# A change to a kernel

A Trainium2 kernel in raw Bass. Each change is traced through the code before it is run; then its result is given, and at the end why.

## The inputs

From the reference program:

~~~python
D_MODEL = 1024
BATCH = 1
SEQ = 256
DEPTH = 2
CHUNK = 64
GDN_HEADS = 4
GDN_DK = 128
GDN_DV = 128
CONV_WIDTH = 4
SWA_HEADS = 8
SWA_KV_HEADS = 2
SWA_DH = 64
SWA_WINDOW = 128
SWA_ROT_DIM = SWA_DH // 4
ROPE_THETA = 500000.0
RET_HEADS = 4
RET_DK = 256
RET_DV = 512
RET_THETA = 10000.0
FFN_DENSE = 2816
N_EXPERTS = 8
TOP_K = 2
FFN_EXPERT = 3584
ALPHA = (2.0 * DEPTH) ** 0.25
BETA = (8.0 * DEPTH) ** -0.25
LN_EPS = 1e-5
NORM_EPS = 1e-6
MASK_VALUE = -1e30
A_QK = GDN_HEADS * GDN_DK
A_V = GDN_HEADS * GDN_DV
B_Q = SWA_HEADS * SWA_DH
B_KV = SWA_KV_HEADS * SWA_DH
EVEN_WIDTHS = (2 * A_QK + A_V, A_V, GDN_HEADS, GDN_HEADS, B_Q, B_KV, B_KV)
EVEN_PROJ = 2 * A_QK + 2 * A_V + 2 * GDN_HEADS + B_Q + 2 * B_KV
D_MIX_EVEN = A_V + B_Q
RET_QK = RET_HEADS * RET_DK
RET_V = RET_HEADS * RET_DV
ODD_WIDTHS = (RET_QK, RET_QK, RET_V, RET_V)
ODD_PROJ = 2 * RET_QK + 2 * RET_V
kernel_name = "hybrid_gdn_swa_retention_moe_block"
~~~

The reference program's inputs, by name, type and shape:

~~~text
x: float32 [1, 256, 1024]
c: float32 [1, 1024]
positions: int32 [1, 256]
cond_w: float32 [2, 1024, 6144]
cond_b: float32 [2, 6144]
ln_w: float32 [2, 2, 1024]
ln_b: float32 [2, 2, 1024]
ev_w_in: float32 [1, 1024, 2824]
ev_conv_w: float32 [1, 4, 1536]
ev_a_log: float32 [1, 4]
ev_dt_bias: float32 [1, 4]
ev_gdn_norm_w: float32 [1, 128]
ev_sinks: float32 [1, 8]
ev_w_out: float32 [1, 1024, 1024]
ffn_w_up: float32 [1, 1024, 5632]
ffn_w_down: float32 [1, 2816, 1024]
od_w_in: float32 [1, 1024, 6144]
od_gn_w: float32 [1, 2048]
od_w_out: float32 [1, 2048, 1024]
moe_w_router: float32 [1, 1024, 8]
moe_b_router: float32 [1, 8]
moe_w_up: float32 [1, 8, 1024, 7168]
moe_w_down: float32 [1, 8, 3584, 1024]
~~~

## The kernel

This version passes the check below. Parts that the changes do not touch are left out, as marked.

~~~python
from contextlib import ExitStack
import numpy as np
import concourse.bass as bass
from concourse import mybir
ALU = mybir.AluOpType
ACT = mybir.ActivationFunctionType
AX = mybir.AxisListType
F32 = mybir.dt.float32
F32R = mybir.dt.float32r
I32 = mybir.dt.int32
P = 128
D = 1024
SEQ = 256
NT = SEQ // P
KC = D // P
# ... lines 16 to 21 left out
SH, SKV, SD = 8, 2, 64
SG = SH // SKV
SROT = SD // 8
RH, RK, RV = 4, 256, 512
# ... lines 26 to 82 left out
    for key in plan:
# ... lines 84 to 90 left out
    return at, count
BY_TILE = (0, 2, 1, 3)
# ... lines 93 to 115 stand in the diff
        return j % 2 == 1 or unit[1] == 0
    return False
def unit_parts(key):
    return 2 if key == ("ffn_down", 5) else 4
def pe_order():
# ... lines 121 to 130 left out
    for l in range(1, N_LEVELS):
# ... lines 132 to 135 left out
        o += [("cond_rows", 1)] if l == ROWS_LEVEL else []
        o += [("cond", 0, u) for u in LEVEL_COND.get(l, ())]
    o += [("u", t) for t in range(NT)] + [("w", t) for t in range(NT)]
# ... lines 139 to 167 stand in the diff
N_UP = 2 * N_PAIRS
N_DOWN = FFE // P // 4
# ... lines 170 to 190 left out
class Steps:
    def __init__(self, eng, sem):
        self.eng, self.sem, self.n, self.base = eng, sem, 0, None
    def do(self, ins):
        ins.then_inc(self.sem, 1)
        self.n += 1
        return self.n
    def wait(self, n=None):
        n = self.n if n is None else n
        self.eng.wait_ge(self.sem, n if self.base is None else self.base + n)
    def then(self, ins):
        self.do(ins)
# ... lines 203 to 214 stand in the diff
          ev_gdn_norm_w, ev_sinks, ev_w_out, ffn_w_up, ffn_w_down, od_w_in, od_gn_w, od_w_out,
          moe_w_router, moe_b_router, moe_w_up, moe_w_down, consts, slots, out):
# ... lines 217 to 222 left out
    with ExitStack() as ctx:
        def sb(name, shape, dt=F32):
            return ctx.enter_context(nc.sbuf_tensor(name, shape, dt))
        S = {n: ctx.enter_context(nc.semaphore(n)) for n in SEMS}
# ... lines 227 to 231 left out
        ring = sb("ring", [P, RING * UNIT])
        xs = sb("xs", [P, NT, D])
# ... lines 234 to 239 stand in the diff
        for k in early:
            cpart[k] = cst[:, off:off + widths[k]]
            off += widths[k]
        ident, ones = cpart["ident"], cpart["ones"]
# ... lines 244 to 331 left out
        cT, eps_n, eps_ln = tiny(KC), tiny(1), tiny(1)
# ... lines 333 to 371 left out
        TWO_PARTS = ("ffn_up", "od_qk")
        units, landed, last_in, before = {}, [0] * RING, [None] * RING, {}
        for i, k in enumerate(stream_units()):
            landed[i % RING] += 32 if k[0] in TWO_PARTS else 16
# ... lines 376 to 383 stand in the diff
            if k[0] != "cond":
                for j in range(unit_parts(k)):
                    part_no[(*k, j)] = len(split_order)
                    if j < unit_parts(k) - 1:
# ... lines 388 to 391 left out
        for k in split_order:
            sem = "w_lo_pool" if by_pool(k[:-1], k[-1]) else "w_lo"
# ... lines 394 to 400 stand in the diff
                for sem, count in marks.items():
                    eng.wait_ge(S[sem], count)
        def part_read(eng, key):
# ... lines 404 to 406 left out
            elif unit in partial:
                eng.wait_ge(S["down_units"], partial.index(unit) + 1)
# ... lines 409 to 416 left out
        def slot_part(eng, key):
            _, w = weights(eng, *key[:-1])
# ... lines 419 to 427 left out
        def weights(eng, *key):
            s, count = units[key]
            eng.wait_ge(weights_in[s], count)
            return s, ring[:, s * UNIT:(s + 1) * UNIT]
# ... lines 432 to 436 left out
        def filled(eng, *key):
            b, n = fills[key]
            eng.wait_ge(bank_full[b], n + 1)
            return banks[b], bank_free[b]
# ... lines 441 to 484 left out
        def _(sp):
# ... lines 486 to 509 left out
            def load(s, views):
# ... lines 511 to 513 left out
                for i, view in enumerate(views):
# ... lines 515 to 518 left out
                    sp.dma_start(part, view).then_inc(weights_in[s], 16)
            sp.dma_start(c_row, c[0].rearrange("(k p) -> k p", p=P)).then_inc(S["c_in"], 16)
            sp.dma_start(cst[:, 0:2 * P], consts[:, 0:2 * P]).then_inc(S["ident_in"], 16)
            sp.dma_start(bias_rows[0:96], cond_b.rearrange("l (r q) -> (l r) q", q=P)).then_inc(S["bias_in"], 16)
            for key in stream_units():
                s, _ = units[key]
# ... lines 525 to 542 left out
            def slot_rows(first):
                sp.dma_start(tok, slots[bass.ds(first, P)]).then_inc(S["rows_in"], 16)
            def next_rows(it):
                sp.wait_ge(S["tok_hi"], it * 2 + 2)
# ... lines 547 to 550 left out
            for a in range(RING, N_UNITS + 1):
                split(sp, "w_lo", 0, 2 * (a - RING) + 2)
                expert_unit(a // N_UNITS, a % N_UNITS, a)
                if a == 2 * RING:
                    sp.wait_ge(S["slots_in"], 16 * 2 * NT)
# ... lines 556 to 562 left out
            def over_item(it):
                e = sp.value_load(over_int[0:1, bass.ds(it - NE, 1)], min_val=0, max_val=NE - 1)
                for a in range(N_UNITS):
                    split(sp, "w_lo", it, 2 * (a - RING) + 2)
                    expert_unit(e, a, a)
                    if a == 2 * RING:
# ... lines 569 to 575 stand in the diff
        def _(pe):
            mm = nc.tensor.matmul
            pe.wait_ge(S["ident_in"], 16)
            pe.wait_ge(S["c_act"], 1)
            bank, full = to_fill(pe, "cT")
            nc.tensor.transpose(bank[:, 0:KC], c_row, ident[0:KC, 0:KC]).then_inc(full, 1)
            rows_next = [0]
            def cond_rows(n=1):
                for l, u in cond_order[rows_next[0]:rows_next[0] + n]:
                    b = BATCH_OF[l, u]
                    bank, full = to_fill(pe, "cond_rows", b) if (l, u) == COND_BATCHES[b][0] else (banks[ROWS_BANK], None)
                    _, w = weights(pe, "cond", l, u)
                    w = w.rearrange("p (k n) -> p k n", k=KC)
                    col = N_COND * l + u
                    for k in range(KC):
                        j = k % 4
                        last = mm(bank[32 * j:32 * j + 32, :], zc[:, k, 31 - col:63 - col], w[:, k],
                                  start=(l, u) == COND_BATCHES[b][0] and k < 4, stop=False)
                    last.then_inc(S["cond_used"], 1)
                    if (l, u) == COND_BATCHES[b][-1]:
                        for j in range(4):
                            last = mm(bank[32 * j:32 * j + 2 * N_COND, j * P:(j + 1) * P], ident[0:96, j:96:4],
                                      bias_rows[0:96], start=False, stop=True)
                        last.then_inc(bank_full[ROWS_BANK], 1)
# ... lines 600 to 610 stand in the diff
                return mm(bank, lhs[0], rhs[0], start=False, stop=stop)
            def turn(stage, waits, order=(0, 1, 2, 3)):
                for i in order:
# ... lines 614 to 620 left out
            def h_ready(n):
                return lambda half, t: pe.wait_ge(S["h_ready"], 4 * n + (2 * t + half if n else 2 * half + t) + 1)
# ... lines 623 to 662 left out
            nc.tensor.transpose(bank[:, 0:48], conv_rows, ident[0:48, 0:48]).then_inc(full, 1)
# ... lines 664 to 684 left out
            pe.wait_ge(S["squared"], 1)
# ... lines 686 to 691 left out
            for t in range(NT):
                bank, full = to_fill(pe, "g_row", t)
                mm(bank[:], ones, g_rhs[:, GH * t:GH * t + GH], start=True, stop=True).then_inc(full, 1)
            cond_rows()
            for i in range(4):
                pe.wait_ge(S["l2_diag"], i // 2 + 1)
                bank, full = to_fill(pe, "l2_row", i)
                mm(bank[:], ones, norm[:, 512 * i:512 * i + 512], start=True, stop=True).then_inc(full, 1)
            pe.wait_ge(S["b_rhs"], 1)
            for t in range(NT):
                bank, full = to_fill(pe, "b_row", t)
                mm(bank[:], ones, b_rhs[:, GH * t:GH * t + GH], start=True, stop=True).then_inc(full, 1)
            cond_rows()
            bank, full = to_fill(pe, "g_after")
            mm(bank[:, 0:NTH], cpart["after"], g_tok, start=True, stop=True).then_inc(full, 1)
# ... lines 707 to 716 left out
            for name, other in (("kk", lambda t, h: kbT[:, GH * t + h]), ("qk", qT)):
                for t in range(NT):
                    if name == "kk":
                        taken(pe, "b_row", t)
                    bank, full = to_fill(pe, name, t)
# ... lines 722 to 728 stand in the diff
                for h in range(GH):
                    last = nc.tensor.transpose(bank[:, h * P:(h + 1) * P], Y[:, GH * t + h], ident)
                last.then_inc(full, 1)
            pe.wait_ge(S["rope_done"], 2)
            for t in range(NT):
                bank, full = to_fill(pe, "att_T", t)
                for g in range(SG):
                    last = nc.tensor.transpose(
                        bank[:, g * P:(g + 1) * P],
                        att_qk[:, t, 2 * g:2 * g + 2].rearrange("p h d -> p (h d)"), ident)
                last.then_inc(full, 1)
            bank, full = to_fill(pe, "att_T", 2)
            for t in range(NT):
# ... lines 742 to 748 stand in the diff
                for h in range(GH):
                    n = GH * t + h
                    last = mm(bank[:, h * P:(h + 1) * P], lhs[:, n], rhs[:, n], start=True, stop=True)
# ... lines 752 to 763 left out
            for l in range(1, N_LEVELS):
                for t in range(NT):
# ... lines 766 to 769 left out
                        taken(pe, "xax", l - 1, t)
# ... lines 771 to 784 stand in the diff
                taken(pe, "v_tok", t)
                taken(pe, "yay", N_LEVELS - 1, t)
                products(("u", t), Y, vb)
# ... lines 788 to 794 stand in the diff
                    bank, full = to_fill(pe, "prob_T", b, v)
# ... lines 796 to 802 stand in the diff
                    for v in range(SKV):
# ... lines 804 to 816 left out
            for n in range(4):
# ... lines 818 to 825 left out
                if n < 3:
                    v_ready(pe, n)
                    bank, full = to_fill(pe, "kv", n)
                    for h in range(GH):
# ... lines 830 to 837 stand in the diff
                taken(pe, "kv", 2 * t)
                taken(pe, "qk", t)
                bank, full = to_fill(pe, "go", t)
                for h in range(GH):
                    for c_ in range(2):
                        n, rows = 2 * t + c_, slice(CHUNK * c_, CHUNK * c_ + CHUNK)
                        if n:
                            mm(bank[rows, h * P:(h + 1) * P], qdT[:, GH * t + h, rows], state[:, n, h],
                               start=True, stop=False)
# ... lines 847 to 853 stand in the diff
            turn(2, h_ready(1), BY_TILE)
            def down(kind, lhs, n_units, n_chunks, between):
                outs = {(t, h): to_fill(pe, kind, t, h) for t in range(NT) for h in range(2)}
                for i in range(n_units):
                    between(i)
                    parts = unit_parts((kind, i))
                    steps = [(j, t) for j in range(parts) for t in range(NT)]
# ... lines 861 to 876 left out
            def ffn_turn(u):
# ... lines 878 to 880 left out
                for j in range(2):
                    for t in range(NT):
                        last = nc.tensor.transpose(bank[:, (2 * j + t) * P:(2 * j + t + 1) * P],
                                                   ff_a[:, u % 2, t, j * P:(j + 1) * P], ident)
# ... lines 885 to 899 stand in the diff
            def weighted_values(g):
                taken(pe, "ret_s", g)
                for t in range(NT):
                    taken(pe, "od_v", g, t)
# ... lines 904 to 909 left out
            def turn_rows(g):
                for t in range(NT):
                    pe.wait_ge(S["ret_y"], 2 * g + t + 1)
                    bank, full = to_fill(pe, "ret_yT", g, t)
                    for a in range(4):
                        last = nc.tensor.transpose(bank[:, a * P:(a + 1) * P], r_y[:, t, a * P:(a + 1) * P], ident)
# ... lines 916 to 926 stand in the diff
                    for a in range(4):
                        last = nc.tensor.transpose(bank[:, a * P:(a + 1) * P],
# ... lines 929 to 934 stand in the diff
                for j, q0 in ((0, 0), (1, P)):
                    for a in range(2):
                        last = mm(bank[:, j * SEQ:j * SEQ + SEQ - q0], r_qT[:, 2 + a, j * P:(j + 1) * P],
# ... lines 938 to 948 left out
            down("od_out", (yT_hi, yT_lo), 4, RH * RV // P, od_between)
# ... lines 950 to 955 stand in the diff
            mask = [mask2[:, t] for t in range(NT)]
            mm(bank[:, 0:NE], strict, mask[0], start=True, stop=True)
            mm(bank[:, NE:2 * NE], strict, mask[1], start=True, stop=False)
            mm(bank[:, NE:2 * NE], ones, mask[0], start=False, stop=True)
            mm(bank[:, 2 * NE:3 * NE], ones, mask[0], start=True, stop=False)
            mm(bank[:, 2 * NE:3 * NE], ones, mask[1], start=False, stop=True).then_inc(full, 1)
# ... lines 962 to 977 left out
            def item(it, last_one=False):
# ... lines 979 to 1000 left out
                for i in range(N_DOWN):
                    item_taken(pe, it, "act_T", i)
                    for half in range(2):
# ... lines 1004 to 1012 left out
                        if half == 0:
                            last.then_inc(S["piece_used"], 1)
                            if i == 0:
                                act_turn(N_PAIRS - 1)
                                if last_one:
# ... lines 1018 to 1020 left out
                                    last.then_inc(S["hot_turned"], 1)
# ... lines 1022 to 1032 left out
            def finish(it):
                finishing(pe, "hot_taken", it, 1, 1)
                for t in range(NT):
                    for h in range(2):
                        item_taken(pe, it, "down", h)
                        mm(banks[BACK_BANKS[t][h]][:], hot_T[:, t], ye[:, h], start=True, stop=True) \
                            .then_inc(S["back_full"], 1)
# ... lines 1040 to 1050 left out
        def _(act):
# ... lines 1052 to 1055 left out
            act.dma_start(xs[:], x[0].rearrange("(t p) d -> p t d", p=P)).then_inc(S["x_in"], 16)
# ... lines 1057 to 1060 left out
            f(c_row, c_row, ACT.Silu).then_inc(S["c_act"], 1)
            def cond(l, u):
                if l == 1:
                    if u < 10:
                        act.wait_ge(S["h_ready"], 8)
                    else:
                        act.wait_ge(S["ln_done"], 4)
# ... lines 1068 to 1073 stand in the diff
                f(to, src, func, scale=scale).then_inc(free, 1)
            def turned(stage, order=(0, 1, 2, 3)):
                for i in order:
                    half, t = i // 2, i % 2
                    bank, _ = filled(act, "hT", stage, i)
# ... lines 1079 to 1093 left out
            def cond_kept(b):
                bank, free = filled(act, "cond_rows", b)
                f(acc[:, b % 2], bank[:], ACT.Copy).then_inc(free, 1)
# ... lines 1097 to 1099 left out
            for i in range(2):
                act.wait_ge(S["angle_ready"], i + 1)
                f(trig[:, i], ang[i], ACT.Sin).then_inc(S["trig_ready"], 1)
# ... lines 1103 to 1106 left out
            act.wait_ge(S["pads_zero"], 1)
# ... lines 1108 to 1121 left out
            act.wait_ge(S["gate_in"], 2)
            f(g_a, g_a, ACT.Exp, scale=-1.0).then_inc(S["gate_exp"], 1)
            f(g_b, g_b, ACT.Exp).then_inc(S["gate_exp"], 1)
            f(alog, alog, ACT.Exp).then_inc(S["gate_exp"], 1)
            act.wait_ge(S["h_ready"], 4)
# ... lines 1127 to 1129 left out
            for name, lo in (("q_act", 0), ("k_act", GH), ("v_act", 2 * GH)):
                act.wait_ge(S["conv_done"], lo // GH + 1)
# ... lines 1132 to 1136 left out
            last.then_inc(S["squared"], 1)
            bank, free = filled(act, "l2")
            f(l2_col, bank[:, 0:2 * NTH], ACT.Sqrt, bias=eps_n).then_inc(free, 1)
            for t in range(NT):
                bank, _ = filled(act, "g_row", t)
# ... lines 1142 to 1182 left out
            def normalise(stage):
                for t in range(NT):
                    act.wait_ge(S["resid_var"], NT * stage + t + 1)
                    f(rstd[:, t:t + 1], aggr[:, t, 1:2], ACT.Sqrt, bias=eps_ln).then_inc(S["resid_rstd"], 1)
                    act.wait_ge(S["norm_in"], NT * stage + t + 1)
# ... lines 1188 to 1194 stand in the diff
            normalise(0)
            turned(2, BY_TILE)
            for i in range(FILLS):
                act.dma_start(slots[i * SEQ:(i + 1) * SEQ], x[0]).then_inc(S["slots_out"], 16)
            def ffn_turned(u):
                bank, _ = filled(act, "ffn_T", u)
                f(ffT_hi[:, 2 * u:2 * u + 2], bank[:].rearrange("p (j s) -> p j s", j=2), ACT.Copy) \
                    .then_inc(S["rows_hi"], 1)
            for u in range(FFN // 256):
                split_ahead("ffn_up", u)
                for t in range(NT):
                    if u >= 2:
# ... lines 1207 to 1219 stand in the diff
            normalise(1)
            turned(3, BY_TILE)
            def turned_rows(g):
                for t in range(NT):
                    bank, _ = filled(act, "ret_yT", g, t)
# ... lines 1225 to 1232 stand in the diff
                for t in range(NT):
# ... lines 1234 to 1239 stand in the diff
                for t in range(NT):
# ... lines 1241 to 1246 stand in the diff
                split_ahead("od_out", i)
                if i == 0:
# ... lines 1249 to 1254 left out
            turned(4, BY_TILE)
            for half in range(2):
# ... lines 1257 to 1262 stand in the diff
                bank, _ = filled(act, "rows_T", half)
                f(heT_hi[:, 4 * half:4 * half + 4], heads(bank), ACT.Copy).then_inc(S["tok_hi"], 1)
# ... lines 1265 to 1271 left out
            def weigh():
                act.wait_ge(S["weighed_by"], 1)
                for t in range(NT):
# ... lines 1275 to 1277 left out
                    last.then_inc(S["weighed"], 1)
            def item(it, first=False, earlier=None):
# ... lines 1280 to 1288 left out
                for u in range(N_UNITS):
                    if u == RESULT_UNIT + 2 and earlier is not None:
                        result(earlier)
                    if u in (RESULT_UNIT + 2, RESULT_UNIT + 4) and not first and it == LAST_ITEM:
                        t = (u - RESULT_UNIT - 2) // 2
                        f(xs[:, t], xs[:, t], ACT.Copy, scale=ALPHA).then_inc(S["scaled"], 1)
# ... lines 1295 to 1299 left out
                    if 2 <= u <= N_UP and u % 2 == 0:
                        bank, _ = item_filled(act, it, "act_T", u // 2 - 1)
                        f(eT_hi[:, 2 * u - 4:2 * u], heads(bank), ACT.Copy).then_inc(S["act_hi"], 1)
                    if u == N_UP + 1:
                        if last:
                            finishing(act, "hot_turned", it, 1, 1)
                            f(hot_T, banks[HOT_BANK][:, 0:NT * P].rearrange("p (t j) -> p t j", t=NT), ACT.Copy) \
                                .then_inc(S["hot_taken"], 1)
                        for half in range(2):
                            bank, _ = item_filled(act, it, "rows_T", half)
# ... lines 1310 to 1316 left out
        def _(dve):
            V = Steps(dve, S["dve_step"])
            tt, ts, stt = nc.vector.tensor_tensor, nc.vector.tensor_scalar, nc.vector.scalar_tensor_tensor
# ... lines 1320 to 1323 left out
            nc.vector.memset(conv_x[:, :, 0:CONV_W - 1], 0.0).then_inc(S["pads_zero"], 1)
            V.do(nc.vector.memset(zc, 0.0))
            dve.wait_ge(S["ident_in"], 16)
            V.do(tt(cond_row, ident[:, 0:2 * N_COND], ident[:, 32:32 + 2 * N_COND], ALU.add))
            for j in (64, 96):
                V.wait()
# ... lines 1330 to 1335 stand in the diff
                dve.wait_ge(S["positions_in"], 16)
# ... lines 1337 to 1339 left out
                V.wait()
# ... lines 1341 to 1344 left out
                ts(ang[0], ang[2], PI_MAX, -PI_MAX, ALU.min, ALU.max).then_inc(S["angle_ready"], 1)
# ... lines 1346 to 1348 left out
                ts(ang[1], ang[2], PI_MAX, -PI_MAX, ALU.min, ALU.max).then_inc(S["angle_ready"], 1)
            def modulate(l, shift):
                for half in range(2):
# ... lines 1352 to 1357 left out
                    V.wait()
                    for t in range(NT):
                        tt(hs[:, t, cols], hs[:, t, cols], mod[:, a:a + 512], ALU.add).then_inc(S["h_ready"], 1)
# ... lines 1361 to 1369 left out
            def split_to(end):
                for key in split_order[at[0]:end]:
                    if low_mark[key][0] != "w_lo":
                        continue
# ... lines 1374 to 1382 stand in the diff
                tt(w_lo[:, buf], at, w_hi[:, buf].bitcast(F32), ALU.subtract).then_inc(S["w_lo"], 1)
# ... lines 1384 to 1390 left out
            def residual(l, gate, key, t, halves=(0, 1)):
# ... lines 1392 to 1400 left out
                for half in halves:
# ... lines 1402 to 1404 left out
                    else:
                        V.wait()
                    V.do(stt(hs[:, t, cols], xs[:, t, cols], ALPHA, hs[:, t, cols], ALU.mult, ALU.add))
            def moments(t):
                V.wait()
                for k in range(2):
                    V.do(nc.vector.bn_stats(stats[:, t, k], hs[:, t, 512 * k:512 * k + 512]))
                V.wait()
                nc.vector.bn_aggr(aggr[:, t], stats[:, t]).then_inc(S["resid_var"], 1)
            def to_normalise(stage, t):
                dve.wait_ge(S["resid_rstd"], NT * stage + t + 1)
                V.then(nc.vector.reciprocal(rstd[:, t:t + 1], rstd[:, t:t + 1]))
                stt(shift_n[:, t:t + 1], aggr[:, t, 0:1], -1.0, rstd[:, t:t + 1], ALU.mult, ALU.mult) \
                    .then_inc(S["norm_in"], 1)
            def affine(stage, t):
                dve.wait_ge(S["ln_in"], 32 * (stage + 1))
                dve.wait_ge(S["normed"], NT * stage + t + 1)
                V.then(tt(xs[:, t], xs[:, t], ln[:, 0], ALU.mult))
                tt(xs[:, t], xs[:, t], ln[:, 1], ALU.add).then_inc(S["ln_done"], 1)
            def stage_end(stage, rest_of_residual, l, shift):
                def modulated(t):
                    a = shift * D
                    dve.wait_ge(S["mod_ready"], stage + 1)
                    dve.wait_ge(S["normed"], NT * stage + t + 1)
# ... lines 1429 to 1432 left out
                    V.wait()
                    for half in range(2):
                        cols = slice(512 * half, 512 * half + 512)
                        tt(hs[:, t, cols], hs[:, t, cols], mod[:, a + 512 * half:a + 512 * half + 512], ALU.add) \
                            .then_inc(S["h_ready"], 1)
# ... lines 1438 to 1519 left out
            col = lambda a: a[:, :, RK // 2:].unsqueeze(2).broadcast_to([P, NT, SH + SKV, SROT])
# ... lines 1521 to 1688 left out
            def head_norm(g):
                for t in range(NT):
                    bank, _ = filled(dve, "ret_y", g, t)
                    V.then(nc.vector.bn_stats(stats[:, t, 0], bank[:]))
                    nc.vector.bn_aggr(aggr[:, t], stats[:, t, 0]).then_inc(S["ret_var"], 1)
                for t in range(NT):
# ... lines 1695 to 1699 left out
                    ts(r_y[:, t], bank[:], aggr[:, t, 0:1], rstd[:, t:t + 1], ALU.subtract, ALU.mult).then_inc(free, 1)
# ... lines 1701 to 1720 left out
            for i in range(4):
                split_ahead("od_out", i)
                if i == 0:
# ... lines 1724 to 1729 stand in the diff
            bank, free = filled(dve, "router")
            tt(logit, bank[:, 0:NT * NE].rearrange("p (t e) -> p t e", t=NT), over_all(rb, NT), ALU.add).then_inc(free, 1)
            taken(dve, "router")
# ... lines 1733 to 1753 left out
            V.wait()
# ... lines 1755 to 1763 left out
            V.wait()
# ... lines 1765 to 1778 left out
            V.wait()
# ... lines 1780 to 1827 left out
            def make_hot(V):
# ... lines 1829 to 1831 left out
                V.wait()
                tt(hot[:, 0], hot[:, 0], hot[:, 1], ALU.add).then_inc(S["hot_made"], 1)
            def add_back(it, t, h, to):
                cols = slice(512 * h, 512 * h + 512)
                dve.wait_ge(S["base_ready"], t + 1)
                finishing(dve, "back_full", it, 2 * t + h + 1, 2 * NT)
                return tt(to[:, t, cols], xs[:, t, cols], banks[BACK_BANKS[t][h]][:], ALU.add)
            def over_item(it):
                O = Steps(dve, S["over_step"])
                steps = 2 * NT + 1
                O.base = it * steps - NE * steps
                gated(it - 1)
                for t in range(NT):
                    for h in range(2):
                        add_back(it - 1, t, h, xs).then_inc(S["back_free"], 1)
# ... lines 1847 to 1863 left out
            to_normalise(3, 0)
# ... lines 1865 to 1870 stand in the diff
            tt = nc.gpsimd.tensor_tensor
            quad = lambda a, t: a[:, GH * t:GH * t + GH]
            G = Steps(pool, S["pool_step"])
            pool.dma_start(alog, ev_a_log.broadcast_to([P, GH])).then_inc(S["gates_in"], 16)
# ... lines 1875 to 1880 stand in the diff
                        .then_inc(S["ln_in"], 16)
# ... lines 1882 to 1891 left out
            def fold(stage, l, shift):
                pool.wait_ge(S["ln_in"], 32 * (stage + 1))
# ... lines 1894 to 1903 left out
                last.then_inc(S["mod_ready"], 1)
# ... lines 1905 to 1910 left out
            def level(l):
                for t in range(NT):
                    if l == 0:
                        pool.wait_ge(S["trig_ready"], 2)
# ... lines 1915 to 1935 left out
            pool.wait_ge(S["ln_done"], NT)
# ... lines 1937 to 1947 left out
            for h in range(RH):
# ... lines 1949 to 1956 left out
                if h == 0:
                    pool.wait_ge(S["h_ready"], 12)
# ... lines 1959 to 1967 left out
            pool.wait_ge(S["ln_done"], 3 * NT)
# ... lines 1969 to 1982 left out
            for t in range(NT):
                pool.wait_ge(S["scaled"], t + 1)
# ... lines 1985 to 2001 stand in the diff
    args = [nc.dram_tensor(n, a.shape, mybir.dt.from_np(a.dtype), kind="ExternalInput").ap() for n, a in arrays.items()]
# ... lines 2003 to 2007 left out
~~~

## The check

Each version is built for the chip and then run in the instruction-level simulator with its race detector on. The run must end, and the outputs must be finite and agree with the reference within bounds. A version can fail by a data race, a semaphore race, a deadlock, NaN or inf, wrong values, a read of memory that it has not written, or a refusal by the build. The simulator fills memory that was never written with NaN and refuses most reads of bytes that still belong to an earlier tile.

## Change 1, to the kernel above

~~~diff
--- before.py
+++ after.py
@@ -93,23 +93,35 @@
 FIRST_COND = (2, 0, 3, 1)
 ROWS_BANK = 7
 N_COND = 12
-COND_BATCHES = (tuple((0, u) for u in FIRST_COND), tuple((0, u) for u in range(4, N_COND)),
-                tuple((1, u) for u in range(N_COND)))
+COND_BATCHES = (tuple((0, u) for u in FIRST_COND), tuple((0, u) for u in range(4, 10)))
+SUM_COND = ((0, 10), (0, 11)) + tuple((1, u) for u in range(N_COND))
 BATCH_OF = {key: b for b, batch in enumerate(COND_BATCHES) for key in batch}
 ROWS_LEVEL = 1
 LEVEL_COND = {2: (4, 5), 3: (6, 7), 4: (8, 9)}
-UP_COND = {0: (0, 10), 1: (0, 11), 2: (1, 0), 3: (1, 1), 4: (1, 2), 5: (1, 3), 6: (1, 4), 7: (1, 5), 8: (1, 6), 9: (1, 7)}
-DOWN_COND = {0: (1, 8), 2: (1, 9)}
-OD_COND = {0: 10, 1: 11}
+SUM_AT = {
+    ("ffn_up", 1): 0, ("ffn_up", 3): 1, ("ffn_up", 5): 2, ("ffn_up", 7): 3, ("ffn_up", 9): 4,
+    ("ffn_down", 0): 5, ("ffn_down", 2): 6, ("ffn_down", 4): 7,
+    ("od_v", 0): 8, ("od_qk", 1): 9, ("od_g", 1): 10, ("od_v", 2): 11, ("od_qk", 3): 12, ("od_g", 3): 13,
+}
+SPREAD_AT = {
+    ("ffn_up", 4): (0,), ("ffn_up", 6): (1,), ("ffn_up", 8): (2,), ("ffn_up", 10): (3,),
+    ("ffn_down", 2): (4,), ("ffn_down", 4): (5,),
+    ("od_qk", 0): (6,), ("od_g", 0): (7,), ("od_v", 1): (8,), ("od_qk", 2): (9,), ("od_g", 2): (10,), ("od_v", 3): (11,),
+    ("router",): (12, 13),
+}
+def spread_at(*key):
+    return [SUM_COND[n] for n in SPREAD_AT.get(key, ())]
 def stream_units():
     c = lambda l, *n: [("cond", l, i) for i in n]
     e = lambda *n: [("ev_in", i) for i in n]
-    order = c(0, *FIRST_COND) + e(0, 1, 2, 5, 4, 3) + c(0, *range(4, N_COND)) + c(1, *range(N_COND))
+    order = c(0, *FIRST_COND) + e(0, 1, 2, 5, 4, 3) + c(0, *range(4, 10))
     order += [("ev_out", 0), ("ev_out", 1)]
     order += [("ffn_up", i) for i in range(FFN // 256)] + [("ffn_down", i) for i in range(6)]
     for h in range(RH):
         order += [("od_qk", h), ("od_v", h), ("od_g", h)]
     order += [("od_out", i) for i in range(4)]
+    for key, n in SUM_AT.items():
+        order.insert(order.index(key) + 1, ("cond", *SUM_COND[n]))
     return order
 def by_pool(unit, j):
     if unit[0] == "ev_in":
@@ -139,29 +151,29 @@
     o += [("prob_T", b, v) for b in range(3) for v in range(SKV)] + [("pv", t) for t in range(NT)]
     for n in range(4):
         o += ([("ws", n)] if n else []) + ([("kv", n)] if n < 3 else [])
-    o += [("go", t) for t in range(NT)] + [("cond_rows", 2)]
+    o += [("go", t) for t in range(NT)]
     o += [("hT", 1, i) for i in (2, 3, 0, 1)]
     o += [("ev_out", u, t) for u in range(2) for t in range(NT)]
     o += [("hT", 2, i) for i in BY_TILE]
     for u in range(FFN // 256):
-        o += [("ffn_up", u, t) for t in range(NT)] + ([("cond", *UP_COND[u - 1])] if u - 1 in UP_COND else [])
+        o += [("ffn_up", u, t) for t in range(NT)] + [("cond", *k) for k in spread_at("ffn_up", u)]
         o += [("ffn_T", u - 1)] if u else []
     o += [("ffn_down", t, h) for t in range(NT) for h in range(2)] + [("ffn_T", FFN // 256 - 1)]
-    o += [("cond", *key) for key in DOWN_COND.values()]
+    o += [("cond", *k) for i in range(6) for k in spread_at("ffn_down", i)]
     o += [("hT", 3, i) for i in BY_TILE]
     for h in range(RH):
-        o += [("od_qk", h, t) for t in range(NT)]
+        o += [("od_qk", h, t) for t in range(NT)] + [("cond", *k) for k in spread_at("od_qk", h)]
         if h:
-            o += [("cond", 1, OD_COND[h - 1])] if h - 1 in OD_COND else []
             o += [("ret_y", h - 1, t) for t in range(NT)]
-        o += [("od_v", h, t) for t in range(NT)] + [("ret_T", h, t) for t in range(NT)]
-        o += [("od_g", h, t) for t in range(NT)] + [("ret_s", h)]
+        o += [("od_v", h, t) for t in range(NT)] + [("cond", *k) for k in spread_at("od_v", h)]
+        o += [("ret_T", h, t) for t in range(NT)]
+        o += [("od_g", h, t) for t in range(NT)] + [("cond", *k) for k in spread_at("od_g", h)] + [("ret_s", h)]
         if h:
             o += [("ret_yT", h - 1, t) for t in range(NT)]
     o += [("od_out", t, i) for t in range(NT) for i in range(2)]
     o += [("ret_y", RH - 1, t) for t in range(NT)] + [("ret_yT", RH - 1, t) for t in range(NT)]
     o += [("hT", 4, i) for i in BY_TILE]
-    o += [("routerT",), ("router",), ("rank",)]
+    o += [("routerT",), ("router",)] + [("cond", *k) for k in spread_at("router")] + [("rank",)]
     o += [("rows_T", 0), ("rows_T", 1)]
     return o
 N_PAIRS = FFE // 512
@@ -203,12 +215,12 @@
         self.wait()
 SEMS = (
     "hot_ready consts_in ident_in positions_in x_in c_in convw_in abw_in gates_in sinks_in bias_in gdnw_in ln_in gnw_in ret_in router_in late_in "
-    "c_act pads_zero angle_ready trig_ready cond_used h_ready norm_in normed mod_ready gate_in gate_exp conv_done q_act k_act v_act squared "
+    "c_act pads_zero bias_zero sum_bias_in summed angle_ready trig_ready cond_used h_ready norm_in normed mod_ready gate_in gate_exp conv_done q_act k_act v_act squared "
     "l2_diag rope_done k_raw g_rhs b_rhs exp_row dec_exp e_col q_dec level_mask y0_ready score_sub sink_sub "
     "prob_exp sink_exp v_first ssq_ready o_rstd z_w mix_ready resid_var resid_rstd ln_done ffn_silu down_units "
     "od_rope od_gate ret_var ret_rstd ret_y route_in route_exp rank_in over_ready picks_ready slots_out slots_in rows_in w_hi w_lo w_lo_pool "
     "turn_hi rows_hi nw_hi nw_lo piece_used act_hi tok_hi picked_in0 picked_in1 out_done "
-    "weighed_by scaled weighed base_ready hot_made hot_turned hot_taken result_gated back_full back_free first_done "
+    "weighed_by scaled weighed base_ready hot_made hot_turned hot_taken result_gated back_full back_free "
     "dve_step last_step over_step pool_step"
 ).split()
 def trunk(nc, x, c, positions, cond_w, cond_b, ln_w, ln_b, ev_w_in, ev_conv_w, ev_a_log, ev_dt_bias,
@@ -234,6 +246,7 @@
         hs = sb("hs", [P, NT, D])
         mod = sb("mod", [P, 6 * D])
         acc = sb("acc", [P, 2, 512])
+        sum_bias = sb("sum_bias", [P, 512])
         ln = sb("ln", [P, 2, D])
         cst = sb("cst", [P, N_FIRST])
         cpart, off = {}, 0
@@ -376,8 +389,9 @@
             units[k] = (i % RING, landed[i % RING])
             before[k] = last_in[i % RING]
             last_in[i % RING] = k
-        cond_order = [k[1:] for k in stream_units() if k[0] == "cond"]
-        assert cond_order == [k for batch in COND_BATCHES for k in batch]
+        cond_order = [k for batch in COND_BATCHES for k in batch]
+        assert cond_order + list(SUM_COND) == [k[1:] for k in stream_units() if k[0] == "cond"]
+        stream_place = {k: i for i, k in enumerate(stream_units())}
         partial = [k for k in stream_units() if k[0] in ("ffn_down", "od_out") and (k[0], k[1] + 1) in units]
         part_no, used, split_order = {}, {}, []
         for k in stream_units():
@@ -394,7 +408,9 @@
             n_low[sem] += 1
             low_mark[k] = (sem, n_low[sem])
         def slot_read(eng, key):
-            if key[0] == "cond":
+            if key[0] == "cond" and key[1:] in SUM_COND:
+                eng.wait_ge(S["summed"], SUM_COND.index(key[1:]) + 1)
+            elif key[0] == "cond":
                 eng.wait_ge(S["cond_used"], cond_order.index(key[1:]) + 1)
             else:
                 marks = dict(low_mark[(*key, j)] for j in range(unit_parts(key)))
@@ -569,7 +585,7 @@
                         next_rows(it)
             over_loop(sp, over_count(sp), over_item)
             for t in range(NT):
-                sp.wait_ge(S["ln_done" if t else "first_done"], 3 * NT + 1 if t else 1)
+                sp.wait_ge(S["ln_done"], 3 * NT + t + 1)
                 sp.dma_start(out[0, t * P:(t + 1) * P, :], xs[:, t]).then_inc(S["out_done"], 16)
             sp.wait_ge(S["out_done"], 16 * NT)
         @block.tensor
@@ -600,11 +616,19 @@
                 rows_next[0] += n
             def cond(l, u):
                 bank, full = to_fill(pe, "cond", l, u)
+                if (l, u) in SUM_COND:
+                    n = SUM_COND.index((l, u))
+                    pe.wait_ge(S["summed"], n + 1)
+                    mm(bank[:], ones, acc[:, n % 2], start=True, stop=True).then_inc(full, 1)
+                    return
                 b = BATCH_OF[l, u]
                 taken(pe, "cond_rows", b)
                 col = N_COND * l + u
                 mm(bank[:], cond_row[:, col:col + 1].broadcast_to([P, P]), acc[:, b % 2], start=True, stop=True) \
                     .then_inc(full, 1)
+            def spread(*key):
+                for l, u in spread_at(*key):
+                    cond(l, u)
             def three(bank, lhs, rhs, start, stop):
                 mm(bank, lhs[0], rhs[1], start=start, stop=False)
                 mm(bank, lhs[1], rhs[0], start=False, stop=False)
@@ -722,7 +746,6 @@
                     for h in range(GH):
                         last = mm(bank[:, h * P:(h + 1) * P], kT(t, h), other(t, h), start=True, stop=True)
                     last.then_inc(full, 1)
-            cond_rows()
             for t in range(NT):
                 pe.wait_ge(S["y0_ready"], t + 1)
                 bank, full = to_fill(pe, "xt", t)
@@ -742,7 +765,6 @@
                 last = nc.tensor.transpose(
                     bank[:, t * P:(t + 1) * P], att_qk[:, t, SH:SH + SKV].rearrange("p h d -> p (h d)"), ident)
             last.then_inc(full, 1)
-            cond_rows()
             def products(key, lhs, rhs):
                 bank, full = to_fill(pe, *key)
                 t = key[-1]
@@ -771,14 +793,12 @@
                     products(("ax", l, t), amasks[l % 2], X)
                 if l == 1:
                     attention_scores()
-                    cond_rows()
                 for name in ("xax", "yay") if l < N_LEVELS - 1 else ("yay",):
                     for t in range(NT):
                         taken(pe, "ax", l, t)
                         if l > 1:
                             taken(pe, "yay", l - 1, t)
                         products((name, l, t), *((Y, AXs) if name == "xax" else (AXs, Y)))
-                cond_rows()
                 for u in LEVEL_COND.get(l, ()):
                     cond(0, u)
             for t in range(NT):
@@ -788,7 +808,6 @@
             for t in range(NT):
                 taken(pe, "k_tok", t)
                 products(("w", t), kbg, Y)
-            cond_rows()
             for b in range(3):
                 pe.wait_ge(S["prob_exp"], b + 1)
                 for v in range(SKV):
@@ -796,7 +815,6 @@
                     for g in range(SG):
                         last = nc.tensor.transpose(bank[:, g * P:(g + 1) * P], scores[:, b, SG * v + g], ident)
                     last.then_inc(full, 1)
-            cond_rows()
             for t in range(NT):
                 mine = [b for b, (tq, _) in enumerate(BLOCKS) if tq == t]
                 for b in mine:
@@ -830,8 +848,6 @@
                         last = mm(bank[:, h * P:(h + 1) * P], kdec[rows, GH * t + h], vn[rows, GH * t + h],
                                   start=True, stop=True)
                     last.then_inc(full, 1)
-                if n < 2:
-                    cond_rows()
             pe.wait_ge(S["q_dec"], 2)
             for t in range(NT):
                 v_ready(pe, 2 * t + 1)
@@ -847,7 +863,7 @@
                         last = mm(bank[rows, h * P:(h + 1) * P], qkT[:, GH * t + h, rows], vn[:, GH * t + h],
                                   start=not n, stop=True)
                 last.then_inc(full, 1)
-            cond_rows(len(cond_order) - rows_next[0])
+            assert rows_next[0] == len(cond_order)
             turn(1, lambda half, t: taken(pe, "pv", t) if half else pe.wait_ge(S["mix_ready"], t + 1), (2, 3, 0, 1))
             project(("ev_out", 0), 1)
             project(("ev_out", 1), 1, steps=LAST)
@@ -885,15 +901,13 @@
                 last.then_inc(full, 1)
             for u in range(FFN // 256):
                 project(("ffn_up", u), 2, steps=None if u else FIRST)
-                if u - 1 in UP_COND:
-                    cond(*UP_COND[u - 1])
+                spread("ffn_up", u)
                 if u:
                     ffn_turn(u - 1)
             def ffn_between(i):
                 if i == 1:
                     ffn_turn(FFN // 256 - 1)
-                if i > 1 and i - 2 in DOWN_COND:
-                    cond(*DOWN_COND[i - 2])
+                spread("ffn_down", i)
                 taken(pe, "ffn_T", min(2 * i + 1, FFN // 256 - 1))
             down("ffn_down", (ffT_hi, ffT_lo), 6, FFN // P, ffn_between)
             turn(3, h_ready(2), BY_TILE)
@@ -916,11 +930,11 @@
                     last.then_inc(full, 1)
             for h in range(RH):
                 project(("od_qk", h), 3, steps=None if h else FIRST)
-                if h - 1 in OD_COND:
-                    cond(1, OD_COND[h - 1])
+                spread("od_qk", h)
                 if h:
                     weighted_values(h - 1)
                 project(("od_v", h), 3)
+                spread("od_v", h)
                 for t in range(NT):
                     pe.wait_ge(S["od_rope"], 2 * h + t + 1)
                     bank, full = to_fill(pe, "ret_T", h, t)
@@ -929,6 +943,7 @@
                                                    r_qk[:, t, a // 2, (a % 2) * P:(a % 2 + 1) * P], ident)
                     last.then_inc(full, 1)
                 project(("od_g", h), 3)
+                spread("od_g", h)
                 for t in range(NT):
                     taken(pe, "ret_T", h, t)
                 bank, full = to_fill(pe, "ret_s", h)
@@ -950,6 +965,7 @@
             turn(4, h_ready(3), BY_TILE)
             pe.wait_ge(S["nw_lo"], 2)
             narrow("router", logit_rows)
+            spread("router")
             pe.wait_ge(S["late_in"], 16)
             pe.wait_ge(S["rank_in"], 1)
             bank, full = to_fill(pe, "rank")
@@ -1068,6 +1084,9 @@
                 bank, free = filled(act, "cond", l, u)
                 scale = 1.0 if u // 2 in (1, 4) else 0.0
                 f(mod[:, 512 * u:512 * u + 512], bank[:], ACT.Copy, bias=scale).then_inc(free, 1)
+            def spread(*key):
+                for l, u in spread_at(*key):
+                    cond(l, u)
             def copy(key, to, view=None, func=ACT.Copy, scale=1.0):
                 bank, free = filled(act, *key)
                 src = bank[:] if view is None else view(bank)
@@ -1188,7 +1207,6 @@
                     f(xs[:, t], hs[:, t], ACT.Identity, bias=shift_n[:, t:t + 1], scale=rstd[:, t:t + 1]) \
                         .then_inc(S["normed"], 1)
             turned(1, (2, 3, 0, 1))
-            cond_kept(2)
             split_to(part_no["ev_out", 0, 0] + BUFS)
             for u in range(2):
                 split_ahead("ev_out", u)
@@ -1207,13 +1225,11 @@
                         taken(act, "ffn_up", u - 2, t)
                     bank, _ = filled(act, "ffn_up", u, t)
                     f(ff_s[:, u % 2, t], bank[:, 0:256], ACT.Silu).then_inc(S["ffn_silu"], 1)
-                if u - 1 in UP_COND:
-                    cond(*UP_COND[u - 1])
+                spread("ffn_up", u)
                 if u:
                     ffn_turned(u - 1)
             for i in range(6):
-                if i > 1 and i - 2 in DOWN_COND:
-                    cond(*DOWN_COND[i - 2])
+                spread("ffn_down", i)
                 split_ahead("ffn_down", i)
                 if i == 0:
                     ffn_turned(FFN // 256 - 1)
@@ -1225,8 +1241,7 @@
                     f(yT_hi[:, 4 * g:4 * g + 4, t * P:(t + 1) * P], heads(bank), ACT.Copy).then_inc(S["rows_hi"], 1)
             for h in range(RH):
                 split_ahead("od_qk", h)
-                if h - 1 in OD_COND:
-                    cond(1, OD_COND[h - 1])
+                spread("od_qk", h)
                 if h:
                     deviations("ret_var", "ret_rstd", NT * (h - 1), eps_n)
                 split_ahead("od_v", h)
@@ -1234,6 +1249,7 @@
                     if h >= 2:
                         filled(act, "ret_y", h - 2, NT - 1)
                     copy(("od_v", h, t), r_v[:, h % 2, t])
+                spread("od_v", h)
                 for t in range(NT):
                     copy(("ret_T", h, t), r_qT[:, :, t * P:(t + 1) * P], heads)
                 split_ahead("od_g", h)
@@ -1241,6 +1257,7 @@
                     if h >= 2:
                         act.wait_ge(S["ret_y"], 2 * (h - 2) + NT)
                     copy(("od_g", h, t), r_g[:, h % 2, t], func=ACT.Silu)
+                spread("od_g", h)
                 if h:
                     turned_rows(h - 1)
             for i in range(4):
@@ -1257,6 +1274,7 @@
                 if half:
                     copy(("routerT",), logit_rows, lambda b: b[0:NE, 0:SEQ])
                 f(w_hi[:, half], half_landed(act, 0, 0, half), ACT.Copy).then_inc(S["w_hi"], 1)
+            spread("router")
             act.wait_ge(S["route_in"], 1)
             f(e12, e12, ACT.Exp).then_inc(S["route_exp"], 1)
             for half in range(2):
@@ -1330,6 +1348,7 @@
                 V.do(tt(cond_row, cond_row, ident[:, j:j + 2 * N_COND], ALU.add))
             V.wait()
             bank, free = filled(dve, "cT")
+            V.do(nc.vector.tensor_copy(cT, bank[:, 0:KC]))
             nc.vector.tensor_copy(zc[:, :, 31], bank[:, 0:KC]).then_inc(free, 1)
             def turns():
                 dve.wait_ge(S["consts_in"], 16)
@@ -1374,9 +1393,32 @@
                     dve.wait_ge(S["w_hi"], part_no[key] + 1)
                     tt(part_buffer(key, 1), slot_part(dve, key), part_buffer(key, 0).bitcast(F32),
                        ALU.subtract).then_inc(S["w_lo"], 1)
+                    sum_cond(key, 2 if key[-1] == 3 or key[:-1] == ("ffn_down", 5) else 1)
                 at[0] = max(at[0], end)
             def split_ahead(*key):
                 split_to(parts_ahead(key))
+            sums = [0]
+            def sum_cond(key, steps):
+                for _ in range(steps):
+                    n, k = sums[0] // (KC + 1), sums[0] % (KC + 1) - 1
+                    if n == len(SUM_COND) or stream_place["cond", *SUM_COND[n]] > stream_place[key[:-1]]:
+                        return
+                    sums[0] += 1
+                    l, u = SUM_COND[n]
+                    total = acc[:, n % 2]
+                    if k < 0:
+                        filled(dve, "cond", *(SUM_COND[n - 2] if n > 1 else (0, 9)))
+                        dve.wait_ge(S["sum_bias_in"], 16)
+                        col = N_COND * l + u
+                        V.do(ts(total, sum_bias[:], ident[:, col:col + 1], None, ALU.mult))
+                        continue
+                    _, w = weights(dve, "cond", l, u)
+                    V.wait()
+                    last = stt(total, w[:, 512 * k:512 * k + 512], cT[:, k:k + 1], total, ALU.mult, ALU.add)
+                    if k < KC - 1:
+                        V.do(last)
+                    else:
+                        last.then_inc(S["summed"], 1)
             def rest(it, n, slot, buf):
                 split(dve, "w_hi", it, n + 1)
                 at = ring[:, slot * UNIT + (n % 2) * PIECE:slot * UNIT + (n % 2 + 1) * PIECE]
@@ -1724,6 +1766,7 @@
                     head_norm(RH - 1)
                 if i == 1:
                     turned_rows(RH - 1)
+            assert sums[0] == (KC + 1) * len(SUM_COND)
             narrow_lo(rw, 2)
             stage_end(2, lambda t: residual(1, 2, lambda t, half: ("od_out", t, half), t), 1, 3)
             dve.wait_ge(S["late_in"], 16)
@@ -1865,6 +1908,7 @@
             V.do(add_back(count + LAST_ITEM, 1, 1, hs))
             moments(1)
             to_normalise(3, 1)
+            affine(3, 0)
             affine(3, 1)
         @block.gpsimd
         def _(pool):
@@ -1875,6 +1919,9 @@
             pool.dma_start(dtb, ev_dt_bias.broadcast_to([P, GH])).then_inc(S["gates_in"], 16)
             pool.dma_start(sinks, ev_sinks.broadcast_to([P, SH])).then_inc(S["sinks_in"], 16)
             pool.dma_start(gdnw, ev_gdn_norm_w.broadcast_to([P, GD])).then_inc(S["gdnw_in"], 16)
+            nc.gpsimd.memset(sum_bias[:], 0.0).then_inc(S["bias_zero"], 1)
+            pool.wait_ge(S["bias_zero"], 1)
+            pool.dma_start(sum_bias[0:2 * N_COND], cond_b.rearrange("l (u n) -> (l u) n", n=512)).then_inc(S["sum_bias_in"], 16)
             def load_ln(stage):
                 for i, w in enumerate((ln_w, ln_b)):
                     pool.dma_start(ln[:, i], w[stage // 2, stage % 2:stage % 2 + 1, :].broadcast_to([P, D])) \
@@ -1985,17 +2032,13 @@
                 pool.wait_ge(S["weighed"], t + 1)
                 G.then(tt(xs[:, t], xs[:, t], picked[0][:, t], ALU.add))
                 tt(xs[:, t], xs[:, t], picked[1][:, t], ALU.add).then_inc(S["base_ready"], 1)
-            pool.wait_ge(S["ln_in"], 32 * 4)
-            pool.wait_ge(S["normed"], 3 * NT + 1)
-            G.then(tt(xs[:, 0], xs[:, 0], ln[:, 0], ALU.mult))
-            tt(xs[:, 0], xs[:, 0], ln[:, 1], ALU.add).then_inc(S["first_done"], 1)
 _INS = ["x", "c", "positions", "cond_w", "cond_b", "ln_w", "ln_b", "ev_w_in", "ev_conv_w", "ev_a_log", "ev_dt_bias",
         "ev_gdn_norm_w", "ev_sinks", "ev_w_out", "ffn_w_up", "ffn_w_down", "od_w_in", "od_gn_w", "od_w_out",
         "moe_w_router", "moe_b_router", "moe_w_up", "moe_w_down"]
 def kernel(**inputs):
     import concourse.bacc as bacc
     from concourse.bass_utils import run_bass_kernel_spmd
-    nc = bacc.Bacc("TRN2", target_bir_lowering=False, num_devices=1)
+    nc = bacc.Bacc("TRN2", target_bir_lowering=False, num_devices=1, dynamic_dma_scratch_size=4096)
     arrays = {f"in_{n}": np.ascontiguousarray(inputs[n]) for n in _INS}
     arrays["in_consts"] = np.concatenate(
         [np.asarray(v, np.float32) for v in constant_table().values()], axis=1)
~~~

### Trace

1. Hunks in order.
- Tables: `COND_BATCHES` shrinks to 4+6 units, `SUM_COND` holds 14, and `SUM_AT`, `SPREAD_AT` and the stream order are new.
- `pe_order`: the `cond_rows` 2 fill goes and cond fills move.
- `SEMS`: adds `bias_zero`, `sum_bias_in`, `summed`; drops `first_done`.
- `sum_bias` [P,512] is new, 2 KiB per partition.
- `slot_read` waits on `summed` for the summed units.
- SP output waits only on `ln_done`.
- PE: `cond` gets a ones-matmul path, many `cond_rows()` calls go, `spread` calls come.
- ACT: `spread` is added and `cond_kept(2)` removed.
- DVE: the `cT` copy, `sum_cond`, an assert and `affine(3, 0)` are new.
- Pool: memset and bias DMA are added; the final tile-0 affine is removed.
- Builder: `dynamic_dma_scratch_size=4096`.

2. Arithmetic. `cond_b` seen as "(l u) n" with n=512 gives 24 rows, row 12l+u on partition 12l+u. `ts(total, sum_bias[:], ident[:, col:col+1], None, ALU.mult)` keeps only row `col`. Eight `stt` steps add `w[:, 512k:512k+512] * cT[:, k]`. The matmul with `ones` sums over partitions and broadcasts. The slot is 8·512 = 4096 wide, the same (k n) layout `cond_rows` uses. ACT still adds 1.0 for the scale units, so the value is right. The `stt` operand order matches the one in `residual`.

3. Who writes `cT` and `sum_bias`? `V.do(nc.vector.tensor_copy(cT, bank[:, 0:KC]))` follows `filled(dve, "cT")`, and each `stt` comes after `V.wait()`, whose count includes it. The later `zc` copy on the same FIFO engine frees the bank. For `sum_bias`, the memset increments `bias_zero`, Pool waits 1, the DMA fills 24 rows, and DVE waits `sum_bias_in` 16. All 128 partitions are written before the read. fp32 tensors with [P,1] scalars in SBUF are legal on VectorE, and every AP starts at partition 0.

4. Hazards on `acc`. n=0 writes `acc[:,0]` and n=1 writes `acc[:,1]`, both after `filled(dve, "cond", 0, 9)`. Matmuls complete in order, and (0,9) is the last reader from the two row batches, so both halves are free. For n=2, the wait is on matmul (0,10), which waited `summed` 1 and read `acc[:,0]`. n=13 waits n=11 likewise. Inside one sum, `V.wait()` before every `stt` orders the same-engine read after write, which the Trainium skill's VectorE page says the DRAIN does not do. The last `stt` increments `summed`, and PE waits n+1. SP overwrites the slot only after the same count.

5. Does the assert `sums[0] == 126` hold? The diff hunk ends at `if unit[0] == "ev_in":` and the next printed line is its return, so `by_pool` is False for all later units and DVE splits them. A four-part unit gives 1+1+1+2 = 5 steps, and `ffn_down` 5 gives 4. Each sum needs 9.
- n=0 becomes available at up2: up2 and up3 give 10. The tenth finds cond 1 placed after up3 and returns.
- n=1: up4, up5. n=2: up6, up7. n=3: up8, up9. n=4: up10, down0. n=5: down1, down2. n=6: down3, down4.
- n=7: down5 gives 4, od_qk0 gives 5, exactly 9.
- n=8: od_g0, od_qk1. n=9: od_v1, od_g1. n=10: od_qk2, od_v2. n=11: od_g2, od_qk3. n=12: od_v3, od_g3. n=13: od_out0, od_out1.
The total is 126 before the assert.

6. Can DVE and PE wait on each other? n=2 begins with the split of up6 part 0 and needs PE's cond after up4. That needs `summed` 1, issued at up3 part 3. n=6 begins at down3 and needs cond 4, in `ffn_between(2)` ahead of down2; `summed` 5 comes at down0. n=7 at down5 needs cond 5 at down4. n=8 at od_g0 needs cond 6 after od_qk0. n=9 at od_v1 needs cond 7 after od_g0. n=13 at od_out0 needs cond 11 after od_v3. Each required PE point precedes the unit being split by a unit or more, and none needs that split. The exact lookahead in `parts_ahead` is left out; a cycle would need a lookahead of several units.

7. The other direction: every spread follows its sum. Cond 3 at up10 needs up9; cond 7 at od_g0 needs od_qk0; cond 9 at od_qk2 needs od_g1; cond 11 at od_v3 needs od_qk3; the router needs od_out1. All hold.

8. Ring. A cond is consumed by the second following unit, so a ring of three or more slots never waits on itself. The total stays 24 conds, so the slot phase at the stream's end is unchanged. `RING` and the loader's inner lines are left out.

9. `mod` reuse. (1,0) to (1,9) wait `h_ready` 8, after layer 0's shifts, scales and first gate. (1,10) and (1,11) wait `ln_done` 4. Layer 1 shift and scale u 0..3 are issued by down4, before stage 1 ends. The gate u 4,5 and u 6..9 are issued by od_v3, before stage 2 ends. (1,10) and (1,11) come at the router, before expert gating. PE, ACT and `pe_order` agree on position: router, conds, rank. The consumers' waits in `fold` and `residual` are left out.

10. `cond_rows` count. The assert wants 10. Two single calls are printed; the others lie in left-out lines, so this count cannot be formed. A miscount would stop the build. Batch 1 now finishes earlier than its first use at level 2, and `cond_rows` 2 has lost its fill, its call and its `cond_kept` together.

11. Tail. Pool's tile-0 affine and `first_done` vanish together. DVE's `affine(3, 0)` waits `ln_in` 128 and `normed` 7, then makes `ln_done` 7; `affine(3, 1)` makes 8. SP waits 3·2+t+1 = 7 and 8. The increments come from one engine in order, so tile 0 is stored after its own affine. Pool's last printed `ln_done` wait is 6.

12. Scratch. The default 16 KiB per partition drops to 4 KiB, freeing more than `sum_bias` takes. The Trainium skill's DMA page gives 9 read and 9 write descriptors per engine for a 128-partition transfer, at 16 bytes each, so the printed Pool DMAs stay small. Left-out Pool DMAs are not counted. The net change is two semaphores.

13. Weighing: no printed line yields a fault. The residual risks are the unseen `cond_rows` calls, the lookahead and the smaller scratch. The riskiest new access is DVE's overwrite of `acc[:, n % 2]` while PE may still read it, closed by `filled(dve, "cond", *(SUM_COND[n - 2] if n > 1 else (0, 9)))`. The forecast is a pass.

Verdict before the run: it passes the check (chance of passing: 80 in 100).

### Result

The version passed the check. It also gave the right result on a Trainium2 chip.

## Why change 1 passed

A near version deadlocked:

~~~text
DeadlockException: Deadlock detected!
simulate(): machine quiescent with 8 timeline(s) still parked — deadlock:
  Core 0: DVE waits for ACT, ACT waits for SP, SP waits for DVE.
  The program has branches, so an instruction said to be still to come may never run.
  Core 0: DVE is stuck at I-14545 (EventSemaphore, just before kernel.py:1394): w_hi (Sem174) is 102 and must be >= 103. ACT I-11386 (Activation, kernel.py:1106) would add 1, but ACT is stuck at it; 437 more instructions would add to it.
[cut]
~~~

From that version to this one:

~~~diff
--- before.py
+++ after.py
@@ -1394,5 +1394,5 @@
                     tt(part_buffer(key, 1), slot_part(dve, key), part_buffer(key, 0).bitcast(F32),
                        ALU.subtract).then_inc(S["w_lo"], 1)
-                    sum_cond(key, 2 if key[-1] == unit_parts(key[:-1]) - 1 else 1)
+                    sum_cond(key, 2 if key[-1] == 3 or key[:-1] == ("ffn_down", 5) else 1)
                 at[0] = max(at[0], end)
             def split_ahead(*key):
~~~

The tightest place is sum n=7, the unit `("cond", 1, 5)`, which the stream puts after `("ffn_down", 4)`. Until `("od_v", 0)`, only `("ffn_down", 5)` and `("od_qk", 0)` carry its nine steps. `unit_parts` gives the first of these two parts, the other four.

The passing line, `2 if key[-1] == 3 or key[:-1] == ("ffn_down", 5) else 1`, yields 2+2 and 1+1+1+2. That is exactly 9, so `summed` reaches 8 before DVE waits for any part of `("od_v", 0)`. The near line gave 1+2 and 5, in all 8, leaving one step for after that wait.

The message fits. Parts before `("od_v", 0)` number 24+8+44+22+4 = 102, so `w_hi` 102 with 103 wanted is part 0 of that unit. It names DVE waiting for ACT, ACT for SP, and SP for DVE. Likely ACT lacks the loaded slot, and SP holds the load at `eng.wait_ge(S["summed"], SUM_COND.index(key[1:]) + 1)` for the slot of n=7. This matches a ring of three slots, since `("od_v", 0)` is the third unit after it. `RING` itself is left out.

The rule comes from the code: a sum must finish before DVE waits on the unit that reuses its slot.

The trace in hindsight. Steps 5 and 8 decided it. Step 5 counted n=7 as 4 then 5, "exactly 9", and step 8 tied consumption to the second following unit, which keeps a three-slot ring moving. The recount agrees: 14 sums of 9 steps make 126.



Steps 6, 8, 9, 10 and 12 rested partly on left-out lines: `parts_ahead`, `RING`, the consumers' waits, the other `cond_rows` calls and the unseen Pool DMAs. The lookahead remark in step 6 was a guess. The pass settles the ten-unit count, since `assert rows_next[0] == len(cond_order)` held. It also settles that this schedule ends with the smaller scratch, in the simulator and on the chip.

To carry over. When work is interleaved by a per-part quota and its end releases a ring slot, count the steps given before the first wait on the unit that reuses that slot, especially across a unit with fewer parts. A correct overall total does not show this.
